# A change to a kernel

A Trainium2 kernel in raw Bass. Each change is traced through the code before it is run; then its result is given, and at the end why.

## The inputs

From the reference program:

~~~python
D_MODEL = 1024
BATCH = 1
SEQ = 256
DEPTH = 2
N_EVEN = (DEPTH + 1) // 2
N_ODD = DEPTH // 2
D_PLE = 256
D_FF = 4 * D_MODEL
DN_ALPHA = (2.0 * DEPTH) ** 0.25
DN_BETA = (8.0 * DEPTH) ** -0.25
LN_EPS = 1e-5
NEG = -1e30
A_HEADS = 4
A_DH = D_MODEL // 8
A_W = A_HEADS * A_DH
A_CONV = 4
A_CHUNK = 64
B_HEADS = 8
B_DH = 64
B_W = B_HEADS * B_DH
B_KV = 2
B_HPG = B_HEADS // B_KV
B_KVW = B_KV * B_DH
B_CMP_LEN = 32
B_CMP_STRIDE = 16
B_CMP_HID = 128
B_SEL_BLK = 64
B_SEL_N = 16
B_WIN = 512
B_QBLK = 64
C_HEADS = 8
C_DN = 128
C_DR = 64
C_DV = 128
C_QL = 512
C_KVL = 256
C_IDX_HEADS = 8
C_IDX_DH = 64
C_IDX_DR = 32
C_TOPK = 256
C_QBLK = 128
ROPE_BASE = 10000.0
EVEN_SIZES = (A_W, A_W, A_W, A_W, A_HEADS, A_HEADS, B_W, B_KVW, B_KVW, B_KVW, B_KVW, B_KVW, B_KVW, 3 * B_HEADS)
ODD_SIZES = (C_QL, C_KVL, C_DR, C_IDX_DH, C_IDX_HEADS)
N_MIXERS = 4
GROUP_W = D_MODEL // N_MIXERS
HEAD_DIM = 64
N_HEADS = GROUP_W // HEAD_DIM
D_FF_2 = 2816
FFN_RESID = 0.5
SC_WIDTH = 3
def setup_inputs(seed=0):
    out = dict(first_inputs(seed))
    for name, value in second_inputs(seed + 1).items():
        if name != "x":
            out[name + "_2"] = value
    return out
def setup_inputs(seed=0):
    import zlib
    import numpy as np
    out = dict(_drawn_inputs(seed))
    spreads = {}
    factors = {'e_a_i_b': 8.0,
     'e_a_norm': 7.669,
     'e_b_cmp_pos': 5.885,
     'e_b_g_b': 8.0,
     'o_q_norm': 6.538,
     'o_kv_norm': 8.0,
     'o_ik_g': 6.574,
     'o_ik_b': 7.288}
    for name, (base, spread) in spreads.items():
        noise = np.random.default_rng([zlib.crc32(name.encode()), seed]).standard_normal(out[name].shape)
        drawn = base * np.exp(spread * noise) if base else spread * noise
        out[name] = __import__('jax').numpy.asarray(drawn.astype(out[name].dtype))
    for name, factor in factors.items():
        out[name] = (out[name] * factor).astype(out[name].dtype)
    return out
~~~

## The kernel

This version passes the check below. Parts that the changes do not touch are left out, as marked.

~~~python
from contextlib import ExitStack
import numpy as np
from concourse import mybir
F32 = mybir.dt.float32
I32 = mybir.dt.int32
ALU = mybir.AluOpType
ACT = mybir.ActivationFunctionType
AX_X = mybir.AxisListType.X
P = 128
T = 256
D = 1024
KD = D // P
# ... lines 13 to 19 left out
PROJ2 = 21
# ... lines 21 to 23 left out
UNITS2 = 2 * 3 * FF2 + PROJ2 + KD
# ... lines 25 to 28 left out
FFN_UNITS = (EVEN_UNITS, EVEN_UNITS + TAIL_UNITS + ODD_UNITS,
             *(FIRST_UNITS + l * UNITS2 + n * (3 * FF2 + PROJ2 + KD) for l in range(LAYERS) for n in range(2)))
SCW, CMW = 3, 31
# ... lines 32 to 59 left out
OWN_TAPS, PRODUCTS = 16, 4
ADDED = 2 * CMW - OWN_TAPS
# ... lines 62 to 64 left out
    at, out = 0, {}
# ... lines 66 to 72 left out
PER_LAYER = {"unit": UNITS2, "proj": PROJ2, "even": (PROJ2 + 1) // 2, "odd": PROJ2 // 2}
# ... lines 74 to 78 left out
    def mark(self, label):
        assert self.labels[self.marked % len(self.labels)] == label, (self.labels[self.marked % len(self.labels)], label)
        self.marked += 1
        return self.sem, 1
    def at(self, label, layer=0):
        return self.sem, self.labels.index(label) + 1 + layer * len(self.labels)
class Walk:
# ... lines 86 to 88 left out
    def value(self, what, more=0):
        return self.n[what] + more
# ... lines 91 to 94 left out
class Core:
    def __init__(self, nc, ctx):
# ... lines 97 to 101 left out
        self.sq = self.tiles("sq", KD)
        self.tmp = self.tiles("tmp", KD)
        self.cat = self.tiles("cat", KD)
        self.spare = self.sb("spare", 1)
        self.std = self.tiles("std", 2)
# ... lines 107 to 115 left out
        self.even_out = self.sem("even_out")
        self.odd_out = self.sem("odd_out")
# ... lines 118 to 142 left out
        self.h_sums = flat(self.sq).rearrange("p (s k c) -> p s k c", s=4, k=4)
        self.x_sums = flat(self.cat).rearrange("p (b s c) -> p b s c", b=HELD, s=4)
        self.silu = [flat(self.hid), flat(self.hid_act)]
        self.shared, self.upper, self.lower = flat(self.hid), flat(self.hid_act), flat(self.rstd)
        self.copied = flat(self.std)
# ... lines 148 to 153 left out
    def bank(self, i, width=T):
        return self.psum[:, i, :].rearrange("p (n t) -> p n t", t=width)
# ... lines 156 to 158 left out
    def eps(self, value):
        a = COLC["eps"][0] + EPS[value]
# ... lines 161 to 163 left out
        self.ap, self.at, self.top = ap, 0, 0
# ... lines 165 to 260 left out
class Ffn:
    def __init__(self, n):
        before = [self.shape(i) for i in range(n)]
        self.gated, self.tiles, self.ins, self.pairs, self.jobs, self.downs = self.shape(n)
        self.n, self.units, self.lead = n, FFN_UNITS[n], LEADS[n]
        self.lead0 = sum(LEADS[:n])
        self.hid0 = sum(x[1] for x in before)
        self.job0 = sum(x[4] + x[5] for x in before)
        self.own = 0 if self.lead else 1
        self.pool0 = sum(x == 0 for x in LEADS[:n])
        self.dve0 = self.job0 - self.pool0
        self.down0 = sum(x[5] for x in before)
        self.pair0 = sum(x[3] for x in before)
        self.silu0 = sum(x[3] for x in before if x[0])
# ... lines 275 to 322 left out
def pe_ffn(k, b, pe, w, fn, n_in, n_out, early, src, turn_out=True, freed=None):
# ... lines 324 to 415 left out
        bank, lhs, rhs = {
            1: (4, f1[:, low], a[:, 0:512]), 2: (0, f2[:, low], c[:, 0:512]), 3: (1, x[:, 3, :], c[:, 512:1024]),
            4: (2, f2[:, high], s[:, 3, :]), 5: (6, x[:, 0, :], s[:, 0, :]), 6: (5, x[:, 1, :], s[:, 1, :]),
            7: (3, x[:, 2, :], s[:, 2, :])}[name]
# ... lines 420 to 476 left out
    for p in last_pairs:
        if p == fn.downs - 1 and turn_out:
# ... lines 479 to 560 left out
    at = 6 * fn.n
# ... lines 562 to 577 left out
def pool_inner_sums(k, b, pool, fn, between=None):
    low, high = half(0), half(1)
    for p in range(fn.downs):
# ... lines 581 to 591 left out
        if between is not None and p in (HELD, HELD + 2):
            between((p - HELD) // 2)
# ... lines 594 to 599 left out
    for tt in range(2):
# ... lines 601 to 617 left out
def act_half_square(k, s, act, tt, src, scale, eps, done=None):
# ... lines 619 to 654 left out
    for tt in range(2):
# ... lines 656 to 690 left out
def dve_rms_gained(k, s, dve, g, n, tt, gain, turning=None):
# ... lines 692 to 703 left out
class Second:
    def __init__(self, k, arena):
# ... lines 706 to 712 left out
        self.zd = tiles(2)
# ... lines 714 to 718 left out
        self.na = tiles(2)
        self.w1, self.nw, self.u = tiles(2), tiles(2), tiles(2)
        self.run, self.run_before, self.e_inv, self.e_before = self.w1, self.nw, self.u, self.na
# ... lines 722 to 724 left out
        self.at, self.rt, self.bt, self.kt = tiles(2), tiles(2), tiles(2), tiles(2)
        self.v_tok, self.a_tok = tiles(2), tiles(2)
        self.b_tok, self.k_tok = tiles(2), tiles(2)
# ... lines 728 to 731 left out
        self.m = [chunked(k.sq, i) for i in range(4)] + [chunked(k.tmp, i) for i in range(2)] + whole[0:2]
# ... lines 733 to 738 left out
        self.on_stats = [small[:, 64 * i + 24:64 * i + 32].rearrange("p (h c) -> p h c", h=4) for i in range(2)]
        self.on_std = [small[:, 64 * i + 32:64 * i + 36] for i in range(2)]
# ... lines 741 to 743 left out
        self.vsq, self.vc = k.hid, k.hid_act
        self.t2, self.vn = k.cat[:, 4:6, :], k.cat[:, 6:8, :]
# ... lines 746 to 754 left out
        self.squares = k.sq[:, 0:4, :].rearrange("p n t -> p (n t)")
        self.scaled = k.sq[:, 4:8, :].rearrange("p n t -> p (n t)")
        self.y_std, self.x_half, self.x_new, self.x_std = (sem(f"residual_{n}") for n in (
            "std", "new_half", "new", "new_std"))
        self.y_squared, self.y_gained = sem("rows_half_squared"), sem("rows_half_gained")
        self.y = self.z[:, 4:8, :].rearrange("p n t -> p (n t)")
        self.gain_loaded = sem("post_gain_loaded")
        self.padded = sem("zeros_written")
        self.params = sem("params_loaded")
        tt = lambda *names: [f"{n}.{i}" for n in names for i in range(2)]
# ... lines 765 to 779 stand in the diff
        a, b = COL2[name]
        return self.par[:, a:b] if i is None else self.par[:, a + i:a + i + n]
def matrix(h, tt):
    return h % 2 * 4 + h // 2 * 2 + tt
def head_rows(h):
# ... lines 785 to 791 stand in the diff
    def carry():
        return mm(k.psum[0:HEAD, 7, 511:512], k.c("ones")[:, 0:HEAD], k.c("ones")[:, 0:1])
    def at(steps, label):
        return steps.at(label, l)
    def mm(out, lhsT, rhs, start=True, stop=True):
        return pe.matmul(out, lhsT, rhs, start=start, stop=stop, skip_group_check=True)
    def channel_sums(name, what, buf, bank):
        if what == "sq":
            pe.wait_ge(*at(s.act, f"{name}.sq"))
        for i in range(2):
            last = mm(k.bank(bank)[:, 0, :], k.c("ones"), buf[:, i, :], i == 0, i == 1)
        last.then_inc(*s.pe.mark(f"{name}.{what}"))
    for l in range(LAYERS):
# ... lines 805 to 821 left out
        def tile_half(n, part):
            if part == 0:
                free = n - 4 if n < 12 else n - 2
                pe.wait_ge(k.even_out if n % 2 == 0 else k.odd_out,
                           w.value("even" if n % 2 == 0 else "odd", free // 2 + 1))
# ... lines 827 to 874 left out
        pe.wait_ge(k.odd_out, w.value("odd", 6))
        pe.wait_ge(k.even_out, w.value("even", 7))
        channel_sums("vn", "sum", s.z[:, 10:12, :], 5)
# ... lines 878 to 882 left out
        pe.wait_ge(*at(s.dve, "vn.xc"))
        chunk_pairs("ak", (4, 5), s.kt, s.at)
        pe.wait_ge(*at(s.dve, "rkr"))
        mm(k.psum[:, 1, :], k.c("block64"), s.rkr.rearrange("p n t -> p (n t)")).then_inc(*s.pe.mark("bonus"))
# ... lines 887 to 890 left out
        prod("n1", 0, m[2], s.n[0])
        tile_half(15, 0)
        pe.wait_ge(*at(s.dve, "ak"))
        channel_sums("vn", "sq", s.vsq, 5)
# ... lines 895 to 897 left out
        pe.wait_ge(*at(s.dve, "n1"))
        prod("n2", 3, m[0], s.n[1])
        tile_half(16, 0)
        pe.wait_ge(*at(s.act, "p8"))
        pe.wait_ge(*at(s.dve, "n2"))
        prod("n3", 0, m[2], s.n[0])
        tile_half(16, 1)
        pe.wait_ge(*at(s.dve, "vn"))
        for c in range(2):
            for i in range(2):
                last = pe.transpose(k.bank(4, P)[:, c * 2 + i, :], s.vn[:, i, c * P:c * P + P], k.c("ident"))
        last.then_inc(*s.pe.mark("v_norm_tok"))
        pe.wait_ge(*at(s.dve, "n3"))
# ... lines 911 to 915 left out
        token_pairs("rb", (0, 1), s.bt, s.rt)
# ... lines 917 to 919 left out
        token_pairs("rk", (4, 5), s.kt, s.rt)
        tile_half(17, 1)
        pe.wait_ge(*at(s.act, "far"))
        prod("x1", 2, m[3], s.n[1])
        tile_half(18, 0)
        pe.wait_ge(*at(s.dve, "rb.1"))
        turn(s.at, 1, "a_tok")
        turn(s.pc[:, 4:6, :], 3, "v_tok")
        pe.wait_ge(*at(s.dve, "x1"))
        prod("x2", 0, m[3], s.n[0])
        pe.wait_ge(*at(s.dve, "rk.1"))
        turn(s.bt, 4, "b_tok")
        turn(s.kt, 5, "k_tok")
        tile_half(18, 1)
        pe.wait_ge(*at(s.act, "a_tok"))
        for i in range(2):
            for c in range(2):
                out = k.bank(1)[:, i, c * P:c * P + P]
                mm(out, k.c("headsel")[0:4, i * P:i * P + P], s.p("sg_b")[0:4, :], True, False)
                for h in (2 * i, 2 * i + 1):
                    rows, _ = head_rows(h)
                    last = mm(k.bank(1)[rows, i, c * P:c * P + P], s.vn_tok[:, c, h * HEAD:h * HEAD + HEAD],
                              s.sg_wt[:, h * P:h * P + P], False, True)
# ... lines 943 to 948 stand in the diff
        for h in range(4):
            rows, i = head_rows(h)
            for tt in range(2):
                for n, c in enumerate(chunks):
                    last = mm(k.bank(2 + n, CHUNK)[rows, 2 * i + tt, :], s.a_tok[c, tt, h * HEAD:h * HEAD + HEAD],
                              s.n[0][c, matrix(h, tt), :])
        last.then_inc(*s.pe.mark("na"))
        pe.wait_ge(*at(s.act, "b_tok"))
        for tt in range(2):
            for h in range(4):
                for c in chunks:
                    last = mm(k.bank(4)[c, tt, h * HEAD:h * HEAD + HEAD], m[5][c, matrix(h, tt), :],
                              s.v_tok[c, tt, h * HEAD:h * HEAD + HEAD])
        last.then_inc(*s.pe.mark("w1"))
        tile_half(19, 1)
        pe.wait_ge(*at(s.act, "k_tok"))
        pe.wait_ge(*at(s.dve, "w1"))
        for tt in range(2):
            for h in range(4):
                for c in chunks:
                    last = mm(k.bank(5)[c, tt, h * HEAD:h * HEAD + HEAD], s.n[0][c, matrix(h, tt), :],
# ... lines 970 to 977 stand in the diff
                assert i == OUT_ROWS[len(rows_of)]
                rows_of[i] = pe_take(k, pe, w)
            last = mm(k.psum[:, 2 * tt + b, :], k.cat[:, i, half(tt)], rows_of[i][:, b * 512:b * 512 + 512],
                      i == OUT_ROWS[0], i == OUT_ROWS[-1])
            if tt == 0 and len(rows_of) == 1 and b == 0:
                pe_hand_back(k, w, last)
            if tt == 1 and b == 0 and i != OUT_ROWS[0]:
                pe_hand_back(k, w, last, 1)
            return last
        def out_row(i, tt):
            out_part(i, tt, 0)
            return out_part(i, tt, 1)
        def chunk_rows(c):
            return slice(CHUNK * (c % 2), CHUNK * (c % 2) + CHUNK), c // 2
        def before_chunk(c):
# ... lines 993 to 995 left out
            for h in range(4):
                rows, i = head_rows(h)
                last = mm(k.psum[tok, 4 + h % 2, i * HEAD:i * HEAD + HEAD], s.na[rows, i, c * CHUNK:c * CHUNK + CHUNK],
                          s.state[rows, c, i, :])
            last.then_inc(*s.pe.mark(f"u{c}"))
        def state_growth(c):
            tok, tt = chunk_rows(c)
            carry()
            for h in range(4):
                rows, i = head_rows(h)
                cols = slice(h * HEAD, h * HEAD + HEAD)
                out = k.psum[rows, 7, i * HEAD:i * HEAD + HEAD]
# ... lines 1008 to 1014 stand in the diff
                at_bank, d = bank + h % 2, slice(i * HEAD, i * HEAD + HEAD)
                mm(k.psum[:, at_bank, d], m[6][:, matrix(h, tt), :], s.u[:, tt, cols], True, False)
                mm(k.psum[:, at_bank, d], m[7][:, matrix(h, tt), :], s.v_tok[:, tt, cols], False, False)
                for c in (2 * tt, 2 * tt + 1):
# ... lines 1019 to 1024 stand in the diff
            for i in range(2):
                last = pe.transpose(k.bank(6, P)[:, i, :], s.on_tok[:, tt, i * P:i * P + P], k.c("ident"))
            last.then_inc(*s.pe.mark(f"on_turned.{tt}"))
        pe.wait_ge(*at(s.dve, "nw"))
        pe.wait_ge(k.odd_out, w.value("odd", PROJ2 // 2))
        state_growth(0)
        tile_half(20, 1)
        w.n["even"] += (PROJ2 + 1) // 2
# ... lines 1033 to 1061 stand in the diff
        w.owed += len(OUT_ROWS)
        out_row(2, 1)
        turn_out(1)
        for i in (3, 0, 1, 6, 7):
            out_row(i, 1)
        pe_turn_h(k, pe, g + 1, 0, k.h_tok)
        pe.wait_ge(*at(s.dve, "yc.1"))
        out_row(4, 1)
        out_row(5, 1).then_inc(k.y_done, 1)
# ... lines 1071 to 1077 left out
def second_scalar(k, s, act, w):
    def at(steps, label):
        return steps.at(label, l)
    def square(name):
        act.wait_ge(*at(s.dve, f"{name}.xc"))
        act.activation(s.vsq, s.vc, ACT.Square).then_inc(*s.act.mark(f"{name}.sq"))
    def deviation(name, bank):
        act.wait_ge(*at(s.pe, f"{name}.sq"))
        act.activation(k.std[:, 0, :], k.bank(bank)[:, 0, :], ACT.Sqrt, bias=k.eps(LN_EPS),
                       scale=1.0 / T).then_inc(*s.act.mark(f"{name}.std"))
    def products(first, last):
        for t in range(first, last):
            tile, j = (0, t) if t < CMW else (1, t - CMW + OWN_TAPS)
            out = s.product[:, t % PRODUCTS, :]
            if t == 0:
                act.wait_ge(*at(s.pool, "zs0"))
                act.activation(s.zd[:, 0, :], s.zs[:, 0, 0:T], ACT.Identity, bias=s.p("cm_conv_b", 0),
                               scale=s.p("cm_conv_w", 0)).then_inc(s.product_ready, 1)
                continue
            if t == CMW:
                act.wait_ge(*at(s.dve, "zs1"))
            if t > PRODUCTS:
                act.wait_ge(s.product_added, l * (ADDED - 1) + t - PRODUCTS)
            act.activation(out, s.zs[:, tile, j:j + T], ACT.Identity,
                           scale=s.p("cm_conv_w", tile * CMW + j)).then_inc(s.product_ready, 1)
# ... lines 1103 to 1106 left out
    for l in range(LAYERS):
# ... lines 1108 to 1110 left out
        def tiles_out(first, last):
            for n in range(first, last, 2):
                act.wait_ge(k.proj_ready, w.value("proj", n + 1))
                act.activation(proj2_out(s, n), k.bank(second_bank(n))[:, 0, :], ACT.Copy).then_inc(k.even_out, 1)
        def sigmoid_out(n, out):
            act.wait_ge(k.proj_ready, w.value("proj", n + 1))
            act.activation(out, k.bank(second_bank(n))[:, 0, :], ACT.Sigmoid).then_inc(k.even_out, 1)
# ... lines 1118 to 1125 left out
            act.activation(s.a[:, i, :], k.bank(1)[:, i, :], ACT.Sigmoid, bias=s.p("rk_a0", i))
        act.activation(s.g, k.bank(2), ACT.Copy).then_inc(*s.act.mark("gates"))
        act.wait_ge(*at(s.pe, "kk_sum"))
        act.activation(k.std, k.bank(3), ACT.Sqrt).then_inc(*s.act.mark("kk_std"))
        act.wait_ge(*at(s.dve, "run"))
        act.activation(s.e, s.run, ACT.Exp, scale=-DECAY)
        act.activation(s.e_inv, s.run, ACT.Exp, scale=DECAY)
        act.activation(s.e_before, s.run_before, ACT.Exp, scale=-DECAY).then_inc(*s.act.mark("decays"))
# ... lines 1134 to 1179 stand in the diff
            act.wait_ge(*at(s.dve, f"on_stats.{tt}"))
            act.activation(s.on_std[tt], s.on_stats[tt][:, :, 1], ACT.Sqrt, bias=k.eps(GN_EPS)).then_inc(
                *s.act.mark(f"on_std.{tt}"))
        act_boundary(k, s, act, 3 * l + 1, "ffn2_pre_g", False)
        act_ffn(k, s, act, Ffn(3 + 2 * l))
        if l < LAYERS - 1:
            act.wait_ge(s.params, (l + 2) * 16)
        act_boundary(k, s, act, 3 * l + 2, "ffn1_pre_g" if l < LAYERS - 1 else None, True, Ffn(3 + 2 * l))
def second_vector(k, s, dve, w):
    def at(steps, label):
        return steps.at(label, l)
    def centre(name, src, bank):
        dve.wait_ge(*at(s.pe, f"{name}.sum"))
        dve.scalar_tensor_tensor(s.vc, bc(k.bank(bank)[:, 0, :], 2), -1.0 / T, src, ALU.mult, ALU.add).then_inc(
            *s.dve.mark(f"{name}.xc"))
    def scaled(name, gain, bias):
        dve.wait_ge(*at(s.act, f"{name}.std"))
        dve.reciprocal(k.rstd[:, 0, :], k.std[:, 0, :])
# ... lines 1198 to 1201 left out
        for i in range(2):
            last = dve.tensor_scalar(s.vn[:, i, :], s.t2[:, i, :], s.p(bias, i), None, ALU.add)
        last.then_inc(*s.dve.mark(name))
    def out_stats(tt, bank):
# ... lines 1206 to 1209 left out
        for h in range(4):
            last = dve.bn_aggr(s.on_stats[tt][:, h, :], s.on_parts[tt][:, h, :])
        last.then_inc(*s.dve.mark(f"on_stats.{tt}"))
    def head_out(bank, h):
        return k.psum[:, bank + h % 2, h // 2 * HEAD:h // 2 * HEAD + HEAD]
    def out_normed(tt, bank):
        dve.wait_ge(*at(s.act, f"on_std.{tt}"))
        dve.reciprocal(s.on_rstd[tt], s.on_std[tt])
        dve.drain()
        for h in range(4):
            last = dve.tensor_scalar(s.on_tok[:, tt, h * HEAD:h * HEAD + HEAD], head_out(bank, h),
                                     s.on_stats[tt][:, h, 0:1], s.on_rstd[tt][:, h:h + 1], ALU.subtract, ALU.mult)
        last.then_inc(*s.dve.mark(f"on.{tt}"))
    def out_gated(tt):
        out = k.cat[:, 4:6, half(tt)]
        dve.wait_ge(*at(s.act, "gain_g"))
        dve.wait_ge(*at(s.pe, f"on_turned.{tt}"))
        dve.tensor_tensor(out, k.bank(6, P)[:, 0:2, :], s.g[:, :, half(tt)], ALU.mult)
        dve.drain()
        dve.tensor_tensor(out, out, s.rkr[:, :, half(tt)], ALU.add).then_inc(*s.dve.mark(f"yc.{tt}"))
# ... lines 1230 to 1233 left out
    for l in range(LAYERS):
# ... lines 1235 to 1240 left out
        def tiles_out(first, last):
            for n in range(first, last, 2):
                dve.wait_ge(k.proj_ready, w.value("proj", n + 1))
                dve.tensor_copy(proj2_out(s, n), k.bank(second_bank(n))[:, 0, :]).then_inc(k.odd_out, 1)
        tiles_out(1, 7)
        dve.drain()
        dve.wait_ge(k.even_out, w.value("even", 4))
        now, before = s.pc_raw[:, :, 1:T + 1], s.pc_raw[:, :, 0:T]
# ... lines 1249 to 1262 left out
        dve.wait_ge(k.even_out, w.value("even", 5))
        dve.tensor_tensor(s.zs[:, 1, CMW - 1:], s.z[:, 1, :], s.sz[:, 1, :], ALU.mult).then_inc(*s.dve.mark("zs1"))
        tiles_out(9, 11)
        def taps(first, last):
            for j in range(first, last):
                weight, src, out = s.p("cm_conv_w", CMW + j), s.zs[:, 1, j:j + T], s.zd[:, 1, :]
                dve.drain()
                if j == 0:
                    ins = dve.tensor_scalar(out, src, weight, s.p("cm_conv_b", 1), ALU.mult, ALU.add)
                else:
                    ins = dve.scalar_tensor_tensor(out, src, weight, out, ALU.mult, ALU.add)
            return ins
# ... lines 1275 to 1284 left out
        dve.tensor_scalar(k.rstd, k.std, 1e-12, None, ALU.max)
# ... lines 1286 to 1292 left out
        dve.wait_ge(*at(s.act, "decays"))
        dve.scalar_tensor_tensor(s.at, s.kk, -1.0, s.e_before, ALU.mult, ALU.mult)
        dve.tensor_tensor(s.kt, s.kp, s.e_inv, ALU.mult)
        dve.tensor_tensor(s.rt, s.pc[:, 0:2, :], s.e, ALU.mult)
        dve.drain()
        dve.tensor_tensor(s.bt, s.a, s.e_inv, ALU.mult).then_inc(*s.dve.mark("decayed"))
        for i in range(2):
# ... lines 1300 to 1305 stand in the diff
            dve.tensor_tensor(out.rearrange("p (b q) t -> p b q t", b=2),
                              k.psum[:, first:first + step + 1:step, 0:4 * CHUNK].rearrange("p b (q t) -> p b q t", t=CHUNK),
                              k.c(mask).unsqueeze(1).unsqueeze(1).to_broadcast([P, 2, 4, CHUNK]),
                              ALU.mult).then_inc(*s.dve.mark(mark))
        def masked_tokens(label, banks, out, mask):
            for n in range(2):
                dve.wait_ge(*at(s.pe, f"{label}.{n}"))
# ... lines 1313 to 1317 left out
            dve.tensor_tensor(out, k.bank(bank, CHUNK), other, ALU.add).then_inc(*s.dve.mark(label))
        masked("before", 0, 1, m[1], "near_st", "before")
        masked("before_ts", 2, 1, m[0], "near_ts", "before_ts")
        dve.drain()
        dve.tensor_tensor(s.n[0], m[1], bc(k.c("ident64"), 8), ALU.add).then_inc(*s.dve.mark("n0"))
        masked("before", 0, 1, m[4], "far_st", "far_st")
        tiles_out(13, 15)
# ... lines 1325 to 1332 stand in the diff
        dve.drain()
        for i in range(2):
# ... lines 1335 to 1354 stand in the diff
        dve.wait_ge(*at(s.pe, "nw"))
        dve.tensor_copy(s.nw, k.bank(5)).then_inc(*s.dve.mark("nw"))
        dve.drain()
        dve.tensor_copy(s.u[0:CHUNK, 0, :], s.nw[0:CHUNK, 0, :])
        by_parity = lambda x: x.rearrange("p (i g d) -> p g i d", i=2, g=2)
        def u_chunk(c):
            tok, tt = slice(CHUNK * (c % 2), CHUNK * (c % 2) + CHUNK), c // 2
            dve.wait_ge(*at(s.pe, f"u{c}"))
            dve.tensor_tensor(by_parity(s.u[tok, tt, :]), k.psum[tok, 4:6, 0:P].rearrange("p g (i d) -> p g i d", i=2),
                              by_parity(s.nw[tok, tt, :]), ALU.add).then_inc(*s.dve.mark(f"u{c}"))
        def state_after(c):
            end = c * CHUNK + CHUNK - 1
            dve.wait_ge(*at(s.pe, f"s{c}"))
            grown = k.psum[:, 7, 0:P].rearrange("p (t i) -> p t i", t=2)
            if c > 0:
                for i in range(2):
                    dve.tensor_tensor(s.grown[:, i, 0:HEAD], grown[:, i, :], s.state[:, c, i, :], ALU.add)
                dve.drain()
            for i in range(2):
                last = dve.tensor_scalar(s.state[:, c + 1, i, :], s.grown[:, i, 0:HEAD] if c else grown[:, i, :],
# ... lines 1375 to 1393 stand in the diff
        dve_boundary(k, s, dve, 3 * l + 1, "ffn2_pre_g", lambda: out_gated(1))
        dve_ffn(k, s, dve, Ffn(3 + 2 * l), border(1, l, 1))
        if l < LAYERS - 1:
            dve.wait_ge(s.params, (l + 2) * 16)
        dve_boundary(k, s, dve, 3 * l + 2, "ffn1_pre_g" if l < LAYERS - 1 else None, None, Ffn(3 + 2 * l))
def second_pool(k, s, pool, w, params, gains):
    def at(steps, label):
        return steps.at(label, l)
    def conv(src, weights, taps, out, tiles):
        for i in range(tiles):
            pool.tensor_scalar(out[:, i, :], src[:, i, 0:T], s.p(weights, i * taps), None, ALU.mult)
            for j in range(1, taps):
                pool.tensor_scalar(s.pool_t[:, j % 2, :], src[:, i, j:j + T], s.p(weights, i * taps + j), None,
# ... lines 1407 to 1413 left out
    for l in range(LAYERS):
# ... lines 1415 to 1422 left out
        pool.wait_ge(k.odd_out, w.value("odd", 5))
        pool.wait_ge(k.even_out, w.value("even", 6))
# ... lines 1425 to 1428 left out
        def add_products(first, last):
            for t in range(first, last):
                tile = int(t >= CMW)
                pool.wait_ge(s.product_ready, l * ADDED + t + 1)
                pool.drain()
                pool.tensor_tensor(s.zd[:, tile, :], s.zd[:, tile, :], s.product[:, t % PRODUCTS, :], ALU.add).then_inc(
                    s.product_added, 1)
# ... lines 1436 to 1445 stand in the diff
        pool.drain()
        pool.tensor_tensor(k.cat[:, 0:2, :], k.cat[:, 0:2, :], s.z[:, 8:10, :], ALU.mult).then_inc(
            *s.pool.mark("ya"))
        pool.wait_ge(*at(s.pe, "out.1"))
        pool_first_sums(k, s, pool, Ffn(3 + 2 * l))
        pool.wait_ge(s.x_new, 2 * (3 * l + 2) + 2)
        load_gain(3 * l + 2)
# ... lines 1453 to 1457 left out
class First:
    def __init__(self, k, arena):
# ... lines 1460 to 1474 left out
        self.gate, self.gate_tok = a.tiles(2, 24), k.std[:, 0, 0:16].rearrange("p (t c) -> p t c", t=2)
# ... lines 1476 to 1496 left out
        a.at = both
# ... lines 1498 to 1513 left out
        a.at = max(a.at, a.top)
# ... lines 1515 to 1517 left out
        a.at = both
# ... lines 1519 to 1524 left out
        self.sig = k.sq.rearrange("p k t -> p (k t)").rearrange("p (n c) -> p n c", n=2)
# ... lines 1526 to 1534 left out
        self.pe = Steps(sem("even_products"),
                        "gates gates_turned v c_tok rows0 rows1 s0 s1 num0 num1 rows2 rows3 s2 s3 num2 num3 "
# ... lines 1537 to 1547 left out
        self.oact = Steps(sem("odd_activations"), [
            "std", "ik_std", *[f"r{h}" for h in range(8)], "swapped", "turned", *[f"absorbed{h}" for h in range(8)],
# ... lines 1550 to 1557 left out
def pe_next_tile(k, pe, w):
    t = w.n["proj"]
    if t >= 4:
        pe.wait_ge(k.even_out if t % 2 == 0 else k.odd_out, (t - 4) // 2 + 1)
    w.n["proj"] += 1
    return k.bank(4 + t % 4)[:, 0, :]
def pe_tiles(k, pe, w, tiles):
# ... lines 1565 to 1567 left out
    for products in tiles:
        out = pe_next_tile(k, pe, w)
        for i, (part, rhs) in enumerate(products):
            last = pe.matmul(out, unit[:, part, :], rhs, start=(i == 0), stop=(i == len(products) - 1),
                             skip_group_check=True)
            if i == 0 and w.owed and len(products) > 1:
# ... lines 1574 to 1582 left out
def copy_tile(k, eng, w, t, out):
    eng.wait_ge(k.proj_ready, t + 1)
    src = k.bank(tile_bank(t))[:, 0, :]
    if t % 2 == 0:
        eng.activation(out, src, ACT.Copy).then_inc(k.even_out, 1)
    else:
        eng.tensor_copy(out, src).then_inc(k.odd_out, 1)
# ... lines 1590 to 1599 left out
        self.k, self.f, self.before, self.branches, self.scale = k, f, before, branches, scale
# ... lines 1601 to 1650 left out
    def dve_prob(self, dve, u, tt, gate=None):
# ... lines 1652 to 1668 left out
def out_projected(k, pe, w, n):
    pe_staggered_rows(k, pe, w, lambda i: k.cat[:, i, :], n,
                      lambda tt: pe_turn_h(k, pe, n, 0, k.h_tok) if tt else None)
def even_tensor(k, f, pe, w):
    def mm(out, lhsT, rhs, start=True, stop=True):
        return pe.matmul(out, lhsT, rhs, start=start, stop=stop, skip_group_check=True)
    def tile():
        t = w.n["proj"]
        if t >= 4:
            last_there = t - 4 if t < 8 else t - 2
            pe.wait_ge(k.even_out if t % 2 == 0 else k.odd_out, last_there // 2 + 1)
        w.n["proj"] += 1
        pe_columns(k, pe, w, k.bank(tile_bank(t))[:, 0, :], k.h).then_inc(k.proj_ready, 1)
    def open_tile():
        t = w.n["proj"]
        if t >= 4:
            last_there = t - 4 if t < 8 else t - 2
            pe.wait_ge(k.even_out if t % 2 == 0 else k.odd_out, last_there // 2 + 1)
        w.n["proj"] += 1
# ... lines 1688 to 1701 left out
    for tt in range(2):
# ... lines 1703 to 1705 left out
        for tt in range(2):
# ... lines 1707 to 1741 left out
        for tt in range(2):
# ... lines 1743 to 1788 left out
        for tt in range(2):
# ... lines 1790 to 1803 left out
        for tt in range(2):
# ... lines 1805 to 1807 left out
    pe.wait_ge(k.even_out, 8)
    pe.wait_ge(k.odd_out, 8)
    for tt in range(2):
# ... lines 1811 to 1819 left out
        for tt in range(2):
# ... lines 1821 to 1848 left out
    def gate_part(t, part):
        if part == 0:
            if t >= 18:
                pe.wait_ge(k.even_out if t % 2 == 0 else k.odd_out, (t - 2) // 2 + 1)
# ... lines 1853 to 1857 left out
        if part == 1:
            last.then_inc(k.proj_ready, 1)
            w.owed += 1
            w.n["proj"] += 1
    out_rows = []
    def first_row(i):
# ... lines 1864 to 1868 left out
        for b in range(2):
            last = mm(k.psum[:, b, :], k.cat[:, i, half(0)], out_rows[i][:, b * 512:b * 512 + 512], i == 0, i == KD - 1)
# ... lines 1871 to 1893 left out
    for i in range(KD):
# ... lines 1895 to 1898 left out
        for b in range(2):
            last = mm(k.psum[:, 2 + b, :], k.cat[:, i, half(1)], out_rows[i][:, b * 512:b * 512 + 512], i == 0,
# ... lines 1901 to 1904 left out
def even_scalar(k, f, act, w):
# ... lines 1906 to 1973 left out
    for i in range(16 + 2):
# ... lines 1975 to 1983 left out
        if i == 8:
            act.wait_ge(k.odd_out, 10)
            act.activation(f.o, f.o, ACT.Sigmoid).then_inc(*f.act.mark("sig"))
def even_vector(k, f, dve, w):
# ... lines 1988 to 1994 left out
    def taps(first):
        dve.wait_ge(k.even_out, first // 2 + 1)
        for j in range(A_CONV):
            dve.drain()
            for i in (first, first + 1):
                weight = f.p("conv_w", i * A_CONV + j)
                src = f.qk_raw[:, i, j:j + T]
                if j == 0:
                    last = dve.tensor_scalar(f.qk[:, i, :], src, weight, None, ALU.mult)
                else:
                    last = dve.scalar_tensor_tensor(f.qk[:, i, :], src, weight, f.qk[:, i, :], ALU.mult, ALU.add)
        return last
# ... lines 2007 to 2010 left out
    taps(0)
    taps(2)
    copy(5)
    taps(4)
    copy(7)
    taps(6).then_inc(*f.dve.mark("conv"))
# ... lines 2017 to 2030 left out
    for tt in range(2):
# ... lines 2032 to 2044 left out
        for tt in range(2):
            dve.bn_stats(f.num_parts[:, h, tt, :], f.num[:, h, tt, 0:P])
        dve.drain()
        for tt in range(2):
# ... lines 2049 to 2053 left out
    dve.wait_ge(k.even_out, 5)
# ... lines 2055 to 2096 left out
        for tt in range(2):
# ... lines 2098 to 2145 left out
    def out(tt):
        dve.wait_ge(f.att_out, 8 * tt + 8)
        dve.tensor_copy(k.cat[:, 4:8, half(tt)], k.bank(NSA_OUT[tt], P)).then_inc(*f.dve.mark(f"out{tt}"))
# ... lines 2149 to 2167 left out
def even_pool(k, f, pool):
    pool.wait_ge(k.even_out, 5)
    pool.wait_ge(k.odd_out, 5)
# ... lines 2171 to 2174 left out
    for tt in range(2):
        pool.tensor_tensor(k.cat[:, 0:4, half(tt)], f.hs[:, :, half(tt)], f.o[:, :, half(tt)], ALU.mult).then_inc(
# ... lines 2177 to 2188 left out
def odd_tensor(k, f, pe, w):
# ... lines 2190 to 2204 left out
        for tt in range(2):
            mm(k.psum[:, 0, tt * 8:tt * 8 + 8], k.h[:, i, half(tt)], wt[:, i, 0:8], i + tt == 0, i == KD - 1)
    w.owed += 2
    def out_of_psum(tiles):
        pe.wait_ge(k.even_out, (EVEN_TILES + tiles) // 2)
        pe.wait_ge(k.odd_out, (EVEN_TILES + tiles) // 2)
    out_of_psum(6)
    wt = pe_take(k, pe, w, P)
    for part in range(2):
        out = pe_next_tile(k, pe, w)
        for i in range(4):
# ... lines 2216 to 2220 left out
            mm(k.psum[:, 0, 16 + part:17 + part], k.sq[:, i, half(part)], k.c("ones")[:, 0:1], i == 0, i == 3)
    w.owed += 1
    for i in range(2):
        last = mm(k.bank(1)[:, 0, :], k.c("ones"), k.sq[:, 4 + i, :], i == 0, i == 1)
# ... lines 2225 to 2238 left out
    pe.wait_ge(k.odd_out, (EVEN_TILES + 8) // 2)
# ... lines 2240 to 2242 left out
    mm(k.bank(3)[:, 0, :], k.c("block64"), k.sq[:, 6, :]).then_inc(*f.ope.mark("ik_ss"))
    queries(1)
    out_of_psum(12)
    pe.wait_ge(*f.oact.at("std"))
# ... lines 2247 to 2258 left out
    for tt in range(2):
# ... lines 2260 to 2311 left out
    def row(i, tt):
# ... lines 2313 to 2316 left out
        for b in range(2):
            last = mm(k.psum[:, 2 * tt + b, :], k.cat[:, i, half(tt)], out_rows[i][:, b * 512:b * 512 + 512], i == 0,
# ... lines 2319 to 2343 left out
def odd_scalar(k, f, act, w):
    def copy(t):
        copy_tile(k, act, w, EVEN_TILES + t, odd_tile_out(f, t))
    for t in (0, 2, 4):
        act.wait_ge(k.proj_ready, EVEN_TILES + t + 1)
        src = k.bank(4 + t % 4)[:, 0, :]
        act.activation(k.sq[:, t, :], src, ACT.Square)
        act.activation(odd_tile_out(f, t), src, ACT.Identity, scale=f.p("q_norm", t) if t < 4 else 1.0).then_inc(
            k.even_out, 1)
# ... lines 2353 to 2356 left out
    act.activation(k.std[:, 0, :], k.bank(1)[:, 0, :], ACT.Sqrt, bias=k.eps(LN_EPS), scale=1.0 / 256).then_inc(
        *f.oact.mark("std"))
# ... lines 2359 to 2398 left out
def odd_vector(k, f, dve, w):
    def copy(t):
        copy_tile(k, dve, w, EVEN_TILES + t, odd_tile_out(f, t))
    for t in (1, 3, 5):
# ... lines 2403 to 2406 left out
        last = dve.tensor_tensor(k.sq[:, t, :], out, out, ALU.mult)
# ... lines 2408 to 2410 left out
        last.then_inc(k.odd_out, 1)
# ... lines 2412 to 2416 left out
    dve.tensor_tensor(k.sq[:, 6, :], f.ikc[:, 0, :], f.ikc[:, 0, :], ALU.mult).then_inc(*f.odve.mark("ik_sq"))
    dve.wait_ge(*f.oact.at("std"))
    dve.reciprocal(k.rstd[:, 0, :], k.std[:, 0, :])
    dve.reciprocal(f.q_std, f.q_std)
    dve.drain()
    for tt in range(2):
# ... lines 2423 to 2437 left out
    dve.wait_ge(k.even_out, (EVEN_TILES + 12) // 2)
# ... lines 2439 to 2448 left out
        for tt, cols in enumerate((slice(0, P), slice(P, 3 * P))):
# ... lines 2450 to 2464 left out
        for tt, cols in enumerate((slice(0, P), slice(P, 3 * P))):
            dve.max(f.top[:, tt, :], src[:, cols])
        dve.drain()
        for tt, cols in enumerate((slice(0, P), slice(P, 3 * P))):
# ... lines 2469 to 2478 left out
    def up(n):
        tt, group = divmod(n, 2)
        dve.wait_ge(*f.ope.at(f"up{n}"))
        dve.tensor_copy(k.cat[:, 4 * group:4 * group + 4, half(tt)], k.bank(7, P)).then_inc(*f.odve.mark(f"up{n}"))
# ... lines 2483 to 2494 left out
def odd_pool(k, f, pool):
    pool.wait_ge(*f.oact.at("swapped"))
    pool.wait_ge(k.odd_out, (EVEN_TILES + 16) // 2)
# ... lines 2498 to 2530 left out
        for tt in range(2):
# ... lines 2532 to 2549 left out
        for tt in range(2):
# ... lines 2551 to 2574 left out
    for tt in range(2):
# ... lines 2576 to 2612 left out
        for tt in range(2):
# ... lines 2614 to 2649 left out
    for tt in range(2):
# ... lines 2651 to 2664 left out
def tail_pool(k, f, s, pool, layer, rows, params):
# ... lines 2666 to 2681 left out
    def between(tt):
# ... lines 2683 to 2686 left out
    pool_inner_sums(k, f, pool, Ffn(layer), between)
    for tt in range(2):
        residual(LN2, tt)
def build(nc, x, x_tok, consts, weights, params1, rows1, positions, params2, gains2, out):
    with ExitStack() as ctx:
# ... lines 2692 to 2697 left out
        def between(w):
            w.n["proj"] = EVEN_TILES + ODD_TILES
            w.n["even"] = w.n["odd"] = w.n["proj"] // 2
# ... lines 2701 to 2719 left out
        def _(pe):
# ... lines 2721 to 2726 left out
            between(w)
            second_tensor(k, s, pe, w)
        @block.scalar
        def _(act):
# ... lines 2731 to 2735 left out
            between(w)
            second_scalar(k, s, act, w)
        @block.vector
        def _(dve):
# ... lines 2740 to 2745 left out
            between(w)
            second_vector(k, s, dve, w)
        @block.gpsimd
        def _(pool):
# ... lines 2750 to 2754 left out
            between(w)
            second_pool(k, s, pool, w, params2, gains2)
def constants():
# ... lines 2758 to 2766 left out
    chunked = lambda a: np.concatenate([a[n * CHUNK:(n + 1) * CHUNK, n * CHUNK:(n + 1) * CHUNK] for n in range(2)])
# ... lines 2768 to 2795 left out
    put("inv_freq", np.stack([inv(64)[r % 32], np.where(r < 32, inv(32)[r % 16], 0)], axis=1))
    a = COLC["eps"][0]
    for value, j in EPS.items():
        c[:, a + j] = value
# ... lines 2800 to 2808 left out
def ffn_units(ins, down, lead):
    ins, d = [units_in(a) for a in ins], down.reshape(-1, P, UNIT)
    out = [a[f] for f in range(lead) for a in ins]
    out += [a[f + i] for f in range(lead, len(d), 2) for a in ins for i in range(2)]
    return out + list(d)
def second_units(v, l):
    w_in = v["w_in"][l]
# ... lines 2816 to 2822 stand in the diff
    units += ffn_units([v["ffn2_w_gate"][l], v["ffn2_w_up"][l]], v["ffn2_w_down"][l], LEADS[3 + 2 * l])
    units += [np.zeros((P, UNIT), np.float32)] * PAD2
    assert len(units) == UNITS2
    return units
def second_params(v, l):
    out = np.zeros((P, NCOL2), np.float32)
    for name, _ in VEC2:
        a, b = COL2[name]
        if name == "lora_up":
            out[:, a:b] = np.concatenate([v["rk_w_up"][l], v["rk_a_up"][l], v["rk_g_up"][l]], axis=0)
# ... lines 2833 to 2846 left out
def first_units(v):
    sizes = (512, 512, 512, 512, 4, 4, 512, 128, 128, 128, 128, 128, 128, 24)
    aq, ak, av, ao, ai, af, bq, kc, vc, ks, vs, kw, vw, bg = np.split(v["e_w_in"][0], np.cumsum(sizes)[:-1], axis=1)
    perm = np.concatenate([np.arange(HEAD) + (g * 4 + j) * HEAD for j in range(4) for g in range(2)])
    gates = np.zeros((D, P), np.float32)
    gates[:, 0:24], gates[:, 24:28], gates[:, 28:32] = bg, ai, af
    units = [*units_in(aq), *units_in(ak), *units_in(gates), *square_units(av, 512)]
    queries = units_in(bq[:, perm])
    units += [*units_in(np.concatenate([kc, vc, ks, kw], axis=1)), *queries[0:2]]
    for j in range(2):
        units += [queries[2 + j], *square_units(v["e_b_cmp_w1"][0, j], P)]
    units += [*square_units(np.concatenate([vs, vw], axis=1), 256), *units_in(ao)]
    w_out = v["e_w_out"][0]
    units += list(np.concatenate([w_out[0:512], w_out[512:][perm]], axis=0).reshape(KD, P, UNIT))
    units += first_tail_units(v, 0)
    cq, ckv, kr, ik, iw = np.split(v["o_w_in"][0], [512, 768, 832, 896], axis=1)
    units += list(units_in(np.concatenate([cq, ckv, kr, kr, ik, ik], axis=1)))
# ... lines 2864 to 2881 left out
def first_params(v):
# ... lines 2883 to 2887 left out
    put("g_b", np.concatenate([v["e_b_g_b"][0], v["e_a_i_b"][0], v["e_a_f_b"][0]]), slice(0, 1))
# ... lines 2889 to 2894 left out
    for name in ("ln1_g", "ln1_b", "ln2_g", "ln2_b"):
        put(name, np.concatenate([channels(v[name][l]) for l in range(LAYERS)], axis=1))
# ... lines 2897 to 2921 left out
~~~

## The check

Each version is built for the chip and then run in the instruction-level simulator with its race detector on. The run must end, and the outputs must be finite and agree with the reference within bounds. A version can fail by a data race, a semaphore race, a deadlock, NaN or inf, wrong values, a read of memory that it has not written, or a refusal by the build. The simulator fills memory that was never written with NaN and refuses most reads of bytes that still belong to an earlier tile.

## Change 1, to the kernel above

~~~diff
--- before.py
+++ after.py
@@ -765,15 +765,15 @@
         self.pe = Steps(sem("mixer_products"), [
             "lora", "kk_sum", "before", "before_ts", "vn.sum", "p2", "p2t", "ak", "bonus", "p4", "p4t", "n1", "vn.sq",
             "p8", "n2", "n3", "v_norm_tok", "nd", *tt("rb"), "far", *tt("rk"), "x1", "a_tok", "v_tok", "x2", "b_tok",
-            "k_tok", "spatial", "x3", "na", "w1", "nw", "zn.sum",
-            "s0", "u1", "zn.sq", "s1", "u2", "out.0", "s2", "u3", "on_turned.0", "out.1", "on_turned.1"])
+            "k_tok", "spatial", "x3", "zn.sum", "na", "w1", "nw", "zn.sq",
+            "s0", "u1", "s1", "u2", "s2", "out.0", "u3", "on_turned.0", "out.1", "on_turned.1"])
         self.act = Steps(sem("mixer_activations"), [
             "lora", "gates", "kk_std", "decays", "p2", "vn.sq", "p4", "p4t", "vn.std", "p8", "nd", "v_norm_tok", "far",
-            "a_tok", "v_tok", "b_tok", "k_tok", "na", "gain_g", "zn.sq", "zn.std", "yd", "on_std.0", "on_std.1"])
+            "a_tok", "v_tok", "b_tok", "k_tok", "na", "zn.sq", "gain_g", "zn.std", "yd", "on_std.0", "on_std.1"])
         self.dve = Steps(sem("mixer_elementwise"), [
             "lora_in", "kk_sq", "zs1", "run", "decayed", "rkr", "before", "before_ts", "n0", "far_st", "vn.xc", "p2t",
-            "ak", "n1", "bonus", "n2", "vn", "n3", *tt("rb"), *tt("rk"), "taps", "x1", "x2", "yb", "x3", "w1", "nw",
-            "zn.xc", "s0", "u1", "s1", "u2", "zn", "on_stats.0", "s2", "on.0", "u3", "yc.0", "on_stats.1", "on.1", "yc.1"])
+            "ak", "n1", "bonus", "n2", "taps", "vn", "n3", *tt("rb"), *tt("rk"), "x1", "x2", "x3", "zn.xc", "w1", "nw",
+            "s0", "yb", "u1", "s1", "u2", "s2", "zn", "u3", "on_stats.0", "on.0", "yc.0", "on_stats.1", "on.1", "yc.1"])
         self.pool = Steps(sem("mixer_convolutions"), "zs0 ya")
         self.product_ready, self.product_added = sem("tap_products_ready"), sem("tap_products_added")
     def p(self, name, i=None, n=1):
@@ -785,7 +785,7 @@
     return slice(HEAD * (h % 2), HEAD * (h % 2) + HEAD), h // 2
 def second_bank(n):
     return 4 + n % 4 if n < 12 else 6 + n % 2
-PROJ_Z = {7: 1, 9: 0, 11: 10, 12: 11, 13: 12, 14: 13, 15: 4, 16: 5, 17: 6, 18: 7, 19: 8, 20: 9}
+PROJ_Z = {7: 1, 9: 0, 11: 10, 12: 11, 13: 4, 14: 5, 15: 6, 16: 7, 17: 8, 18: 9, 19: 12, 20: 13}
 def proj2_out(s, n):
     return s.pc_raw[:, n, 1:T + 1] if n < 7 else s.z[:, PROJ_Z[n], :]
 def second_tensor(k, s, pe, w):
@@ -943,6 +943,8 @@
         last.then_inc(*s.pe.mark("spatial"))
         pe.wait_ge(*at(s.dve, "x2"))
         prod("x3", 2, m[3], m[1])
+        pe.wait_ge(s.product_added, (l + 1) * (ADDED - 1))
+        channel_sums("zn", "sum", s.zd, 0)
         tile_half(19, 0)
         pe.wait_ge(*at(s.act, "v_tok"))
         pe.wait_ge(*at(s.dve, "x3"))
@@ -970,8 +972,7 @@
                               s.w1[c, tt, h * HEAD:h * HEAD + HEAD])
         last.then_inc(*s.pe.mark("nw"))
         tile_half(20, 0)
-        pe.wait_ge(s.product_added, (l + 1) * (ADDED - 1))
-        channel_sums("zn", "sum", s.zd, 4)
+        channel_sums("zn", "sq", s.vsq, 0)
         rows_of = {}
         def out_part(i, tt, b):
             if i not in rows_of:
@@ -1008,7 +1009,8 @@
                 mm(out, s.k_tok[tok, tt, cols], s.v_tok[tok, tt, cols], True, False)
                 last = mm(out, s.b_tok[tok, tt, cols], (s.nw if c == 0 else s.u)[tok, tt, cols], False, True)
             last.then_inc(*s.pe.mark(f"s{c}"))
-        def token_out(tt, bank):
+        def token_out(tt, bank, between):
+            between = iter(between)
             for h in (0, 2, 1, 3):
                 rows, i = head_rows(h)
                 cols = slice(h * HEAD, h * HEAD + HEAD)
@@ -1019,6 +1021,8 @@
                     if c > 0:
                         last = mm(k.psum[chunk_rows(c)[0], at_bank, d], s.rt[rows, i, c * CHUNK:c * CHUNK + CHUNK],
                                   s.state[rows, c, i, :], False, c == 2 * tt + 1)
+                if h != 3:
+                    next(between)()
             last.then_inc(*s.pe.mark(f"out.{tt}"))
         def turn_out(tt):
             pe.wait_ge(*at(s.dve, f"on.{tt}"))
@@ -1033,29 +1037,25 @@
         w.n["odd"] += PROJ2 // 2
         pe.wait_ge(*at(s.act, "na"))
         before_chunk(1)
+        pe.wait_ge(*at(s.act, "zn.std"))
+        pe.wait_ge(*at(s.dve, "yb"))
         out_part(2, 0, 0)
-        pe.wait_ge(k.even_out, w.value("even"))
-        channel_sums("zn", "sq", s.vsq, 6)
         pe.wait_ge(*at(s.dve, "u1"))
         state_growth(1)
         out_part(2, 0, 1)
         out_part(3, 0, 0)
         before_chunk(2)
-        token_out(0, 2)
         out_part(3, 0, 1)
+        pe.wait_ge(*at(s.pool, "ya"))
+        out_part(0, 0, 0)
         pe.wait_ge(*at(s.dve, "u2"))
         state_growth(2)
-        pe.wait_ge(*at(s.pool, "ya"))
-        out_row(0, 0)
-        out_row(1, 0)
+        token_out(0, 2, (lambda: out_part(0, 0, 1), lambda: out_part(1, 0, 0), lambda: out_part(1, 0, 1)))
         before_chunk(3)
         pe.wait_ge(*at(s.act, "yd"))
-        out_part(6, 0, 0)
-        turn_out(0)
+        out_row(6, 0)
         pe.wait_ge(*at(s.dve, "u3"))
-        token_out(1, 4)
-        out_part(6, 0, 1)
-        out_row(7, 0)
+        token_out(1, 4, (lambda: out_part(7, 0, 0), lambda: turn_out(0), lambda: out_part(7, 0, 1)))
         pe.wait_ge(*at(s.dve, "yc.0"))
         out_row(4, 0)
         out_row(5, 0).then_inc(k.y_done, 1)
@@ -1134,46 +1134,43 @@
         sigmoid_out(10, s.sz[:, 0, :])
         products(0, 6)
         tiles_out(12, 14)
-        products(6, 12)
+        products(6, 14)
         copy_bank(2, flat(s.m[2]), "p2")
         square("vn")
         tiles_out(14, 16)
-        products(12, 15)
+        products(14, 20)
         copy_bank(2, flat(s.m[0]), "p4")
         copy_bank(3, flat(s.m[1]), "p4t")
-        products(15, 19)
+        products(20, 25)
         deviation("vn", 5)
         copy_bank(2, flat(s.m[2]), "p8")
-        products(19, 23)
+        products(25, 31)
         tiles_out(16, 18)
-        products(23, 26)
+        products(31, 36)
         copy_bank(2, flat(s.m[0]), "nd")
         copy_bank(4, flat(s.vn_tok), "v_norm_tok")
-        products(26, 30)
+        products(36, 42)
         copy_bank(3, flat(s.m[3]), "far")
-        products(30, 35)
+        products(42, ADDED)
         copy_bank(1, flat(s.a_tok), "a_tok")
         copy_bank(3, flat(s.v_tok), "v_tok")
-        products(35, 38)
         copy_bank(4, flat(s.b_tok), "b_tok")
         copy_bank(5, flat(s.k_tok), "k_tok")
-        products(38, 41)
         tiles_out(18, 20)
-        products(41, ADDED)
         act.wait_ge(*at(s.pe, "na"))
         na = s.na.rearrange("p i t -> p (i t)").rearrange("p (n c t) -> p c n t", c=2, t=CHUNK)
         act.activation(na[:, 0], k.bank(2, CHUNK)[:, 0:4, :], ACT.Copy)
         act.activation(na[:, 1], k.bank(3, CHUNK)[:, 0:4, :], ACT.Copy).then_inc(*s.act.mark("na"))
+        square("zn")
         act.wait_ge(*at(s.dve, "bonus"))
         for i in range(2):
             last = act.activation(s.g[:, i, :], s.g[:, i, :], ACT.Identity, scale=s.p("rk_ln_w", i))
         last.then_inc(*s.act.mark("gain_g"))
+        deviation("zn", 0)
         tiles_out(20, PROJ2)
         act.wait_ge(k.odd_out, w.value("odd", PROJ2 // 2))
         w.n["proj"] += PROJ2
         w.n["odd"] += PROJ2 // 2
-        square("zn")
-        deviation("zn", 6)
         act.wait_ge(*at(s.dve, "zn"))
         act.activation(k.cat[:, 6:8, :], s.vn, ACT.Silu).then_inc(*s.act.mark("yd"))
         for tt in range(2):
@@ -1300,6 +1297,7 @@
             last = dve.scalar_tensor_tensor(s.rkr[:, i, :], s.pc[:, i, :], s.p("rk_r_k", i), s.kp[:, i, :],
                                             ALU.mult, ALU.mult)
         last.then_inc(*s.dve.mark("rkr"))
+        taps(0, 3)
         m = s.m
         def masked(label, first, step, out, mask, mark):
             dve.wait_ge(*at(s.pe, label))
@@ -1325,8 +1323,9 @@
         centre("vn", s.z[:, 10:12, :], 5)
         dve.wait_ge(*at(s.pe, "p2t"))
         dve.tensor_copy(flat(m[3]), k.psum[:, 3, :]).then_inc(*s.dve.mark("p2t"))
+        taps(3, 6)
         masked("ak", 4, 1, m[5], "before_st", "ak")
-        taps(0, 2)
+        taps(6, 9)
         add("n1", 0, s.n[0], s.n[1])
         dve.wait_ge(*at(s.pe, "bonus"))
         dve.tensor_tensor(flat(s.rkr), k.psum[:, 1, :], flat(s.pc[:, 4:6, :]), ALU.mult)
@@ -1335,20 +1334,20 @@
             last = dve.scalar_tensor_tensor(s.rkr[:, i, :], s.rkr[:, i, :], s.p("rk_ln_b", i), s.g[:, i, :],
                                             ALU.add, ALU.mult)
         last.then_inc(*s.dve.mark("bonus"))
+        taps(9, 12)
         tiles_out(15, 17)
+        taps(12, 14)
         add("n2", 3, s.n[1], s.n[0])
+        taps(14, OWN_TAPS).then_inc(*s.dve.mark("taps"))
         scaled("vn", "sg_ln_w", "sg_ln_b")
         add("n3", 0, s.n[0], s.n[1])
-        taps(2, 6)
         masked_tokens("rb", (0, 1), m[6], "upto_st")
         masked_tokens("rk", (4, 5), m[7], "upto_st")
         tiles_out(17, 19)
-        taps(6, OWN_TAPS).then_inc(*s.dve.mark("taps"))
         add("x1", 2, s.n[1], s.n[0])
         add("x2", 0, s.n[1], m[1])
-        dve.wait_ge(*at(s.pe, "spatial"))
-        dve.tensor_tensor(k.cat[:, 2:4, :], s.z[:, 12:14, :], k.bank(1), ALU.mult).then_inc(*s.dve.mark("yb"))
         add("x3", 2, s.n[1], s.n[0])
+        centre("zn", s.zd, 0)
         dve.wait_ge(*at(s.pe, "w1"))
         dve.tensor_copy(s.w1, k.bank(4)).then_inc(*s.dve.mark("w1"))
         tiles_out(19, PROJ2)
@@ -1375,19 +1374,20 @@
                                          s.e[:, i, end:end + 1], None, ALU.mult)
             last.then_inc(*s.dve.mark(f"s{c}"))
             dve.drain()
-        centre("zn", s.zd, 4)
         state_after(0)
+        dve.wait_ge(k.even_out, w.value("even", (PROJ2 + 1) // 2))
+        w.n["proj"] += PROJ2
+        w.n["even"] += (PROJ2 + 1) // 2
+        dve.wait_ge(*at(s.pe, "spatial"))
+        dve.tensor_tensor(k.cat[:, 2:4, :], s.z[:, 12:14, :], k.bank(1), ALU.mult).then_inc(*s.dve.mark("yb"))
         u_chunk(1)
         state_after(1)
         u_chunk(2)
+        state_after(2)
         scaled("zn", "cm_ln_w", "cm_ln_b")
+        u_chunk(3)
         out_stats(0, 2)
-        dve.wait_ge(k.even_out, w.value("even", (PROJ2 + 1) // 2))
-        w.n["proj"] += PROJ2
-        w.n["even"] += (PROJ2 + 1) // 2
-        state_after(2)
         out_normed(0, 2)
-        u_chunk(3)
         out_gated(0)
         out_stats(1, 4)
         out_normed(1, 4)
@@ -1436,10 +1436,10 @@
         add_products(1, CMW)
         pool.wait_ge(*at(s.dve, "taps"))
         add_products(CMW, ADDED)
+        pool.wait_ge(k.even_out, w.value("even", 10))
+        pool.wait_ge(k.odd_out, w.value("odd", 9))
         w.n["even"] += (PROJ2 + 1) // 2
         w.n["odd"] += PROJ2 // 2
-        pool.wait_ge(k.even_out, w.value("even"))
-        pool.wait_ge(k.odd_out, w.value("odd"))
         pool.tensor_tensor(s.gx[:, :, SCW - 1:], s.z[:, 4:6, :], s.z[:, 6:8, :], ALU.mult)
         pool.drain()
         conv(s.gx, "sc_conv_w", SCW, k.cat, 2)
@@ -2816,7 +2816,7 @@
     a, b, c, d = np.split(w_in, [768, 1280, 2176], axis=1)
     gate_b, gate_c, xa = np.split(a, 3, axis=1)
     u, vv = np.split(b, 2, axis=1)
-    order = np.concatenate([c, *(d[:, i * P:i * P + P] for i in (1, 3, 0, 2)), vv, u, gate_c, xa, gate_b], axis=1)
+    order = np.concatenate([c, *(d[:, i * P:i * P + P] for i in (1, 3, 0, 2)), vv, gate_c, xa, gate_b, u], axis=1)
     units = ffn_units([v["ffn1_w_gate"][l], v["ffn1_w_up"][l]], v["ffn1_w_down"][l], LEADS[2 + 2 * l])
     rows = v["w_out"][l].reshape(KD, P, UNIT)
     units += list(units_in(order)) + [rows[i] for i in OUT_ROWS]
~~~

### Trace

1. Hunks in order.
- Label lists of `s.pe`, `s.act`, `s.dve`: moved labels.
- `PROJ_Z`: tiles 13–18 go to z4–z9, tiles 19 and 20 to z12 and z13.
- PE: zn.sum moves after x3 into bank 0; zn.sq moves before s0, also bank 0.
- `token_out` takes three callbacks; the output chain (banks 0 and 1 for tt 0) is reordered.
- ScalarE: product batches are redistributed; `square("zn")` and `deviation("zn", 0)` come earlier.
- VectorE: taps are spread out; zn.xc, yb, s2 and zn are moved.
- Pool: waits become even 10 and odd 9.
- `order`: u moves to the end.

2. Does each label list match issue order, since `mark` asserts it? PE: spatial, x3, zn.sum, na, w1, nw, zn.sq, s0, u1, s1, u2, s2, out.0, u3. The callbacks of `token_out(1, 4, ...)` run `turn_out(0)` before the out.1 mark, so on_turned.0, out.1, on_turned.1. The list agrees. ScalarE: na, zn.sq, gain_g, zn.std, yd. VectorE: bonus, n2, taps, vn, n3, then x1, x2, x3, zn.xc, w1, nw, s0, yb, u1, s1, u2, s2, zn, u3, on_stats.0, on.0, yc.0. All agree.

3. Do weights and destinations agree? The split gives a 6 tiles, b 4, c 7, d 4. New order: c at 0–6, d at 7–10, vv at 11 and 12, gate_c at 13 and 14, xa at 15 and 16, gate_b at 17 and 18, u at 19 and 20. `PROJ_Z` sends 13,14 to z4,z5; 15,16 to z6,z7; 17,18 to z8,z9; 19,20 to z12,z13. The consumers are z4:6 × z6:8, then z8:10, and yb's z12:14. The same quantities reach the same tiles.

4. Are Pool's weaker waits enough? It reads z4–z9, tiles 13–18. Even tiles 0 through 18 number 10; odd tiles 1 through 17 number 9. ScalarE alone increments `even_out` in these tiles, in order, and VectorE alone `odd_out`. `w.value` is taken before the totals are added, so the bases are right. The conv starts earlier and writes `s.gx` and `k.cat[:, 0:2]`. Named printed uses of cat in the mixer include t2 (4:6), vn (6:8) and yb (2:4). The definitions of `s.n`, `s.gx` and `s.pool_t` are left out, so whether cat 0:2 had a tenant until nw cannot be seen; the printed lines show none.

5. Tap and product pipeline. ADDED = 62 − 16 = 46, so 45 adds. The tap ranges are 0–3, 3–6, 6–9, 9–12, 12–14, 14–16: all 16 once, each with a drain before it. First trip j = 0 initialises `zd[:, 1]` from zs1, which VectorE wrote earlier. Product ranges 0–6, 6–14, 14–20, 20–25, 25–31, 31–36, 36–42, 42–46 leave no gap.
Can ScalarE stick? Product 13 needs 9 adds, product 24 needs 20, product 30 needs 26; Pool's first 30 adds need only products. Product 35 needs 31 adds, hence the taps mark. It is given after n2 on VectorE. PE's n2 needs p4 and n1, and n3 needs p8; ScalarE issues p4 and p8 before product 31. Tile 15, copied before taps(12, 14), needs nothing from product 35. No cycle.

6. Is zn.sum complete and its bank free? `pe.wait_ge(s.product_added, (l + 1) * (ADDED - 1))` is 45 for l = 0 and 90 for l = 1, after both taps and all adds. The last products precede ScalarE's a_tok copy, and PE already passed spatial, so the wait is met. Bank 0 last held x2, and PE waited on dve x2 before x3. VectorE then reads bank 0 in zn.xc after the zn.sum wait. Between, PE uses banks 2, 3 (na), 4 (w1), 5 (nw), 7 and 6 (tiles 19, 20). zn.sq waits on act zn.sq, which waits on zn.xc, so bank 0 has been read. The PSUM page of the Trainium skill warns that two engines in one bank and quadrant collide; here every pair is ordered.

7. Buffers of zn: vc was read by vn's Square and by `scaled("vn")`; VectorE ran the latter before x2, which PE awaited before the zn.sum that `centre("zn")` waits for, and VectorE waited on vn.std. vsq was read by PE's vn.sq, which ScalarE awaited in `deviation("vn", 5)`. `k.std[:, 0, :]` was read by VectorE's vn reciprocal before x3, and ScalarE waits on zn.xc before writing again. These close.

8. Does PE's zn.sq before s0 cause a cycle? PE waits on act zn.sq. ScalarE needs pe na (earlier) and dve zn.xc. VectorE reaches zn.xc before w1, after x3. PE has issued x3 and zn.sum. Then PE waits dve nw; VectorE needs tile 19, whose second half precedes nw on PE. Then s0 and tile 20. ScalarE copies tile 20 after zn.std, fed by zn.sq. VectorE waits on tile 20 for yb only after state_after(0), and after zn.sq PE waits only for VectorE's nw and `odd_out` before that tile's second half. No cycle.

9. Output chain. PE u1 is issued, then zn.std and yb are awaited, then `out_part(2, 0, 0)` opens bank 0: ScalarE's zn.std read is finished. Bank 1 opens after yb, the last reader of spatial. No other printed PE write lands in bank 1 between spatial and yb. yb also reads z12, written by VectorE with drains between, and z13, through the even count 11.
VectorE u1, PE s1, dve s1, PE u2, dve u2, PE s2, dve s2. Rows are first taken as 2, 3, 0, 1, 6, 7, 4, 5, unchanged in order from before, so the row assertion holds. Row 0 follows ya, row 6 follows yd, rows 4 and 5 follow yc.0.

10. `token_out(0, 2, ...)`: heads 0, 2, 1, 3; `next(between)` runs after 0, 2 and 1, three calls for three callbacks. Does an interleaved out_part disturb accumulation? Token heads use banks 2 and 3; the rows use 0 and 1. Each head's group ends before the next start in that bank clears its bits. u[:, 0] is ready by u1; state 1 by s0. Banks 2 and 3 were last read by ScalarE na, which PE awaited. For tt 1, banks 4 and 5 wait on u3, and state 3 exists because VectorE marked s2 before u3.

11. Tail deadlock test. VectorE after s2 runs scaled zn, using zn.std, then waits pe u3. PE reaches u3 after out.0, with before_chunk(3) needing earlier marks. PE's yd wait needs ScalarE's silu, which needs dve zn, marked before u3. Head 2's callback `turn_out(0)` waits on.0: VectorE needs out.0 and on_std.0; ScalarE gives the latter after yd. Then out_gated(0) gets on_turned.0, and out_stats(1) gets out.1. Everything advances.

12. PE's full even_out wait was removed. Does bank 6 remain protected at `turn_out(0)`? ScalarE copies tile 20 before yd, and PE waits on yd before the turn. Bank 6's second turn waits on.1, after VectorE's out_gated(0) read. Bank 7 growths: s1 follows dve u1, issued after state_after(0); s2 follows dve u2, after state_after(1). Second-half rows in banks 2 and 3 follow on.0, VectorE's last read there. All close.

13. Weighing: counts, labels, banks and waits all close. The riskiest new access is `out_part(2, 0, 0)` over the zn sums in bank 0, closed by `pe.wait_ge(*at(s.act, "zn.std"))`. The remaining exposure is Pool's earlier write of cat 0:2 and gx beside definitions that are left out. The forecast is that the version passes.

Verdict before the run: it passes the check (chance of passing: 82 in 100).

### Result

The version passed the check. It also gave the right result on a Trainium2 chip.

## Why change 1 passed

A near version deadlocked:

~~~text
DeadlockException: Deadlock detected!
simulate(): machine quiescent with 16 timeline(s) still parked — deadlock:
  Core 0: PE waits for ACT, ACT waits for PE.
  The program has branches, so an instruction said to be still to come may never run.
  Core 0: PE is stuck at I-4540 (Matmult, kernel.py:797): mixer_activations (Sem175) is 19 and must be >= 20. ACT I-8908 (Activation, kernel.py:1083) would add 1, but comes 2 instructions after I-8905, where ACT is stuck; 28 more instructions would add to it.
[cut]
~~~

From that version to this one:

~~~diff
--- before.py
+++ after.py
@@ -770,5 +770,5 @@
         self.act = Steps(sem("mixer_activations"), [
             "lora", "gates", "kk_std", "decays", "p2", "vn.sq", "p4", "p4t", "vn.std", "p8", "nd", "v_norm_tok", "far",
-            "a_tok", "v_tok", "b_tok", "k_tok", "na", "gain_g", "zn.sq", "zn.std", "yd", "on_std.0", "on_std.1"])
+            "a_tok", "v_tok", "b_tok", "k_tok", "na", "zn.sq", "gain_g", "zn.std", "yd", "on_std.0", "on_std.1"])
         self.dve = Steps(sem("mixer_elementwise"), [
             "lora_in", "kk_sq", "zs1", "run", "decayed", "rkr", "before", "before_ts", "n0", "far_st", "vn.xc", "p2t",
@@ -1162,14 +1162,14 @@
         act.activation(na[:, 0], k.bank(2, CHUNK)[:, 0:4, :], ACT.Copy)
         act.activation(na[:, 1], k.bank(3, CHUNK)[:, 0:4, :], ACT.Copy).then_inc(*s.act.mark("na"))
+        square("zn")
         act.wait_ge(*at(s.dve, "bonus"))
         for i in range(2):
             last = act.activation(s.g[:, i, :], s.g[:, i, :], ACT.Identity, scale=s.p("rk_ln_w", i))
         last.then_inc(*s.act.mark("gain_g"))
+        deviation("zn", 0)
         tiles_out(20, PROJ2)
         act.wait_ge(k.odd_out, w.value("odd", PROJ2 // 2))
         w.n["proj"] += PROJ2
         w.n["odd"] += PROJ2 // 2
-        square("zn")
-        deviation("zn", 0)
         act.wait_ge(*at(s.dve, "zn"))
         act.activation(k.cat[:, 6:8, :], s.vn, ACT.Silu).then_inc(*s.act.mark("yd"))
~~~

The easiest place to break is the new `channel_sums("zn", "sq", s.vsq, 0)` on PE. It now stands between `tile_half(20, 0)` and `state_growth(0)`, and so before `tile_half(20, 1)`, which finishes tile 20. Its first act is `pe.wait_ge(*at(s.act, f"{name}.sq"))`. ScalarE must therefore square zn before it waits for tile 20. Here it does: `square("zn")` stands right after the `na` mark, and `deviation("zn", 0)` before `tiles_out(20, PROJ2)`.

The near version had both calls after `tiles_out(20, PROJ2)`. In its label list `zn.sq` is number 20 and `gain_g` number 19, which matches the message: `mixer_activations` "is 19 and must be >= 20". I-8908 is the Activation that would add the missing count, the Square of `square("zn")`. ACT is stuck at I-8905, likely in the `proj_ready` wait or copy of tile 20, since the message says ACT waits for PE. PE cannot finish tile 20 until that Square is done.

The rule comes from the code and the message: each engine's stream runs in order, so two waits that each precede the other's increment never end. The kernel before the change could square late because its PE waited for `zn.sq` only after `tile_half(20, 1)`.

The trace in hindsight. The forecast was right. Step 8 decided it: it follows PE's `zn.sq` wait to ScalarE and notes that "ScalarE copies tile 20 after zn.std", the order the near version lacked. Step 13 instead ranks `out_part(2, 0, 0)` as riskiest; that access is held by the `zn.std` and `yb` waits. The recounts hold: 16 taps, 45 adds, product 35 needing 31 adds, even 10 and odd 9 for tiles 13 to 18. Step 4 left Pool's earlier writes of `cat` 0:2 and `gx` open, because definitions are left out; the simulator run with its race detector reported no fault there, and the chip run gave the right result. Step 7 leans on `scaled`, whose middle lines are left out.

To carry over. When a matmul that waits on another engine is moved ahead of the second half of a projection tile, check that the awaited engine gives that mark before its own wait for the tile, and move the label with it.
